# A change to a kernel

A Trainium2 kernel in Tile. Each change is traced through the code before it is run; then its result is given, and at the end why.

## The inputs

From the reference program:

~~~python
D_MODEL = 1024
BATCH = 1
SEQ = 256
DEPTH = 1
MIX_WIDTH = D_MODEL
FNET_WIDTH = MIX_WIDTH // 2
FNET_GROUPS = 4
FNET_GROUP_DIM = FNET_WIDTH // FNET_GROUPS
HEAD_DIM = 64
N_Q_HEADS = (MIX_WIDTH - FNET_WIDTH) // HEAD_DIM
N_KV_HEADS = 2
GQA_GROUP = N_Q_HEADS // N_KV_HEADS
ATTN_WIDTH = N_Q_HEADS * HEAD_DIM
KV_WIDTH = N_KV_HEADS * HEAD_DIM
IN_WIDTH = FNET_WIDTH + ATTN_WIDTH + 2 * KV_WIDTH
D_FF = 2752
GRID_W = 64
AXIS_DIM = HEAD_DIM // 2
ROPE_THETA = 10000.0
Q_BLOCK = 128
EPS = 1e-6
DEPTH_2 = 2
N_A = DEPTH_2 // 2
N_B = DEPTH_2 - N_A
CONV_W = 3
N_HEADS = 8
HEAD_DIM_2 = D_MODEL // N_HEADS
BLOCK = 256
TOPK = 3
Q_CHUNK = 32
ROT_DIM = HEAD_DIM_2 // 4
ROPE_THETA_2 = 500000.0
MEM_LEN = 256
MEM_HEADS = 4
MEM_HEAD_DIM = D_MODEL // MEM_HEADS
D_FF_2 = ((8 * D_MODEL + 3 * 256 - 1) // (3 * 256)) * 256
_drawn_inputs = setup_inputs
def setup_inputs(seed=0):
    out = dict(first_inputs(seed))
    for name, value in second_inputs(seed + 1).items():
        if name != "x":
            out[name + "_2"] = value
    return out
def setup_inputs(seed=0):
    import zlib
    import numpy as np
    out = dict(_drawn_inputs(seed))
    spreads = {}
    factors = {'fnet_b': 2.73,
     'q_norm': 8.0,
     'k_norm': 8.0,
     'norm_mem_2': 8.0,
     'norm_memkv_2': 8.0,
     'norm_ffn_2': 3.566,
     'norm_final_2': 2.799,
     'kv_norm_2': 8.0}
    for name, (base, spread) in spreads.items():
        noise = np.random.default_rng([zlib.crc32(name.encode()), seed]).standard_normal(out[name].shape)
        drawn = base * np.exp(spread * noise) if base else spread * noise
        out[name] = __import__('jax').numpy.asarray(drawn.astype(out[name].dtype))
    for name, factor in factors.items():
        out[name] = (out[name] * factor).astype(out[name].dtype)
    return out
~~~

## The kernel

This version passes the check below. Parts that the changes do not touch are left out, as marked.

~~~python
import fractions
import math
from contextlib import ExitStack
import numpy as np
import concourse.bass as bass
import concourse.tile as tile
from concourse import mybir
F32 = mybir.dt.float32
F32R = mybir.dt.float32r
BF16 = mybir.dt.bfloat16
I32 = mybir.dt.int32
AF = mybir.ActivationFunctionType
ALU = mybir.AluOpType
AX = mybir.AxisListType
PSUM = bass.MemoryType.PSUM
P = 128
T = 256
D = 1024
KB = D // P
EPS = 1e-6
NEG = -3.0e38
MM, AT, FB = 4, 3, 1
TB, WR, WS = 6, 6, 4
WARM, WARM_AFTER = 32, 200
HOLD = 0.5
TCK = dict()
# ... lines 27 to 32 left out
INS = [
# ... lines 34 to 39 left out
def shape_constants():
# ... lines 41 to 49 left out
    inv = inv.astype(np.float32)
    rows = np.repeat(np.arange(4, dtype=np.float32), 64)
    cols = np.tile(np.arange(64, dtype=np.float32), 4)
    ang = np.stack([rows[:, None] * inv[None, :], cols[:, None] * inv[None, :]], 1).astype(np.float64)
    cs, sn = np.cos(ang), np.sin(ang)
    tab = np.stack([np.stack([cs, cs], 2), np.stack([sn, -sn], 2)], 1)
    c["rope1"] = tab.reshape(256, 128).astype(np.float32)
    c["invf"] = np.array([float.fromhex(v) for v in INV_FREQ_2], np.float32).reshape(1, 16)
    k = np.arange(128)
    c["causal"] = np.where(k[None, :] <= k[:, None], 0.0, NEG).astype(np.float32)
    c["ident"] = np.eye(128, dtype=np.float32)
    return c
ENGINES = ("sync", "tensor", "vector", "scalar", "gpsimd")
DMA_NS_PER_BYTE = 1.0 / 360.0
TABLES = {AF.Silu: 1, AF.Exp: 2, AF.Sin: 3}
class Buf:
    def __init__(self, plan, pool, shape, dt, tag, bufs, psum):
        self.plan, self.pool, self.shape, self.dt, self.tag, self.bufs, self.psum = plan, pool, shape, dt, tag, bufs, psum
        self.key = tag
        self.parts = shape[1] if not psum and len(shape) > 2 and shape[1] <= 4 else 1
        self.writer = [None] * self.parts
        self.readers = [[] for _ in range(self.parts)]
        self.tile = None
        self.ops = 0
        self.turn = None
        self.slot = self.first = None
    def view(self):
        return View(self, self.plan.proto(self.shape, self.dt), (), None)
    def place(self):
        if self.tile is None:
            tag = f"{self.tag}_{self.slot}"
            self.tile = self.pool.tile(list(self.shape), self.dt, name=self.plan.name(tag), tag=tag, bufs=1)
        return self.tile
class View:
    def __init__(self, buf, ap, chain, part):
        self.buf, self.ap, self.chain, self.part = buf, ap, chain, part
        self.shape, self.dtype = ap.shape, ap.dtype
    def _then(self, name, *a, **k):
        part = self.part
        if name == "__getitem__" and not self.chain and self.buf.parts > 1 and isinstance(a[0], tuple) and len(a[0]) > 1:
            part = a[0][1]
        return View(self.buf, getattr(self.ap, name)(*a, **k), self.chain + ((name, a, k),), part)
    def __getitem__(self, i):
        return self._then("__getitem__", i)
    def rearrange(self, p, **k):
        return self._then("rearrange", p, **k)
    def to_broadcast(self, s):
        return self._then("to_broadcast", s)
    def bitcast(self, dt):
        return self._then("bitcast", dt)
    def parts(self):
        r = range(self.buf.parts)
        if self.part is None:
            return r
        return (self.part,) if isinstance(self.part, int) else r[self.part]
    def real(self):
        ap = self.buf.place()
        for name, a, k in self.chain:
            ap = getattr(ap, name)(*a, **k)
        return ap
class Op:
    __slots__ = ("i", "eng", "method", "args", "kw", "preds", "succs", "wait", "ready", "dur", "done", "allocs", "bufs", "prio",
                 "table", "nbytes", "start")
def free_size(v):
    n = 1
    for x in v.shape[1:]:
        n *= x
    return n
class Engine:
    def __init__(self, plan, name):
        self.plan, self.name = plan, name
    def __getattr__(self, method):
        def call(*args, **kw):
            self.plan.record(self.name, method, args, kw)
        return call
class Plan:
    def __init__(self, nc):
        import concourse.bacc as bacc
        self.real = nc
        self.scratch = bacc.Bacc("TRN2", target_bir_lowering=False, num_devices=1)
        self.protos = {}
        self.ops = []
        self.n = 0
        self.offset = 0
        self.queues = {}
        for e in ENGINES:
            setattr(self, e, Engine(self, e))
    def name(self, s):
        self.n += 1
        return f"{s}_{self.n}"
    def proto(self, shape, dt):
        k = (tuple(shape), str(dt))
        if k not in self.protos:
            self.protos[k] = self.scratch.dram_tensor(f"proto{len(self.protos)}", tuple(shape), dt, kind="ExternalInput").ap()
        return self.protos[k]
    def tile(self, pool, shape, dt, tag, bufs, psum=False):
        return Buf(self, pool, tuple(shape), dt, tag, bufs, psum).view()
    def cost(self, op, outs, ins):
        o = outs[0] if outs else None
        e, m = op.eng, op.method
        if m == "dma_start":
            return {"sync": 565, "scalar": 667, "gpsimd": 1050}[e]
        n = free_size(o)
        psum = any(v.buf.psum for v in ins)
        if e == "tensor":
            if m == "transpose":
                return 109
            rate = 4.0 if ins[1].dtype == F32 else 4.0 if ins[1].dtype == F32R and n < 256 else 1.0
            return max(rate * n / 2.4, 107 if rate > 1 else 0) + 2.3
        if e == "scalar":
            t = (51 if psum else 93) + n / 1.2
            for k in ("scale", "bias", "accum_out"):
                t += 93 if isinstance(op.kw.get(k), View) else 0
            return t
        if e == "gpsimd":
            return 300 + 165 * n if n <= 32 else 200 + 2 * n
        if m == "tensor_reduce":
            n = free_size(ins[0])
        fast = m in ("tensor_copy", "tensor_scalar") and not psum
        t = 68 + n / (1.92 if fast else 0.96)
        if m in ("tensor_scalar", "scalar_tensor_tensor") and len(ins) > (1 if m == "tensor_scalar" else 2):
            t += 62
        return t + (8 * n if m == "reciprocal" else 0)
    def record(self, eng, method, args, kw):
        op = Op()
        op.i, op.eng, op.method, op.args, op.kw = len(self.ops), eng, method, args, kw
        vs = [a for a in list(args) + list(kw.values()) if isinstance(a, View)]
        first = args[0]
        outs = [first] if isinstance(first, View) else []
        if isinstance(kw.get("accum_out"), View):
            outs.append(kw["accum_out"])
        ins = [v for v in vs if not any(v is o for o in outs)]
        op.preds, op.succs, op.allocs = {}, [], []
        op.prio = op.i + self.offset
        op.table = TABLES.get(args[2], 0) if method == "activation" else 0
        op.nbytes = 0
        if method == "dma_start":
            v = (outs or ins)[0]
            op.nbytes = v.shape[0] * free_size(v) * 4
        op.dur = self.cost(op, outs, ins)
        def after(p):
            if p is not None and p is not op:
                op.preds[p.i] = p
        for v in ins:
            for k in v.parts():
                after(v.buf.writer[k])
                v.buf.readers[k].append(op)
        for v in outs:
            b = v.buf
# ... lines 199 to 204 left out
            for k in v.parts():
                after(b.writer[k])
                for p in b.readers[k]:
                    after(p)
                b.writer[k], b.readers[k] = op, []
        op.bufs = {id(v.buf): v.buf for v in vs}
        for b in op.bufs.values():
            b.ops += 1
        self.ops.append(op)
    def latency(self, a, b):
        if a.method == "dma_start":
            return 0
        if a.eng == b.eng:
            return 0 if a.eng == "tensor" else 130
        if b.eng == "tensor":
            return 250
        return {"tensor": 197, "vector": 130, "scalar": 148, "gpsimd": 75}.get(a.eng, 100)
    def schedule(self):
        import heapq
        ops = self.ops
        for op in ops:
            op.wait, op.ready = len(op.preds), 0.0
            for p in op.preds.values():
                p.succs.append(op)
        free = {k: list(range(q[0])) for k, q in self.queues.items()}
        turn = {k: 0 for k in self.queues}
        pending = {e: [] for e in ENGINES}
        avail = {e: [] for e in ENGINES}
        until = {e: 0.0 for e in ENGINES}
        events = [0.0]
        frees = []
        dma_free, table = 0.0, 0
        left = {}
        last = {}
        for op in ops:
            if not op.wait:
                heapq.heappush(pending[op.eng], (0.0, op.prio, op.i))
        count = 0
        order = []
        parked = {}
        early = {k: set() for k in self.queues}
        def open_for(b):
            return len(free[b.key]) > b.turn - turn[b.key] - sum(t < b.turn for t in early[b.key])
        def unpark(key):
            for x in parked.pop(key, ()):
                heapq.heappush(avail[x.eng], (x.prio, x.i))
        while events:
            now = heapq.heappop(events)
            while events and events[0] <= now:
                heapq.heappop(events)
            while frees and frees[0][0] <= now:
                b = heapq.heappop(frees)[-1]
                free[b.key].append(b.slot)
                unpark(b.key)
            moved = True
            while moved:
                moved = False
                for e in ENGINES:
                    if until[e] > now:
                        continue
                    p, a = pending[e], avail[e]
                    while p and p[0][0] <= now:
                        _, pr, i = heapq.heappop(p)
                        heapq.heappush(a, (pr, i))
                    op = None
                    while a:
                        op = ops[heapq.heappop(a)[1]]
                        for b in op.bufs.values():
                            if b.slot is None and (b.first is not op or not open_for(b)):
                                parked.setdefault(b.key, []).append(op)
                                op = None
                                break
                        if op is not None:
                            break
                    if op is None:
                        continue
                    if op.dur > 500 and e in ("vector", "scalar"):
                        soon = [r for r, pr, _ in p if pr < op.prio and r < now + HOLD * op.dur]
                        if soon:
                            heapq.heappush(a, (op.prio, op.i))
                            heapq.heappush(events, min(soon))
                            continue
                    moved = True
                    for b in op.allocs:
                        b.slot = free[b.key].pop(0)
                        early[b.key].add(b.turn)
                        while turn[b.key] in early[b.key]:
                            early[b.key].remove(turn[b.key])
                            turn[b.key] += 1
                        unpark(b.key)
                    dur = op.dur
                    if op.table and op.table != table:
                        dur += 1283
                        table = op.table
                    op.start = now
                    until[e] = now + dur
                    op.done = now + dur
                    if op.nbytes:
                        dma_free = max(dma_free, now + 1150) + op.nbytes * DMA_NS_PER_BYTE
                        op.done = dma_free + 900
                    heapq.heappush(events, until[e])
                    order.append(op)
                    count += 1
                    for b in op.bufs.values():
                        k = id(b)
                        left[k] = left.get(k, b.ops) - 1
                        last[k] = max(last.get(k, 0.0), op.done)
                        if not left[k]:
                            heapq.heappush(frees, (last[k] + 150, count, b.turn, b.tag, b))
                            heapq.heappush(events, last[k] + 150)
                    for s in op.succs:
                        s.wait -= 1
                        s.ready = max(s.ready, op.done + self.latency(op, s))
                        if not s.wait:
                            heapq.heappush(pending[s.eng], (s.ready, s.prio, s.i))
                            heapq.heappush(events, s.ready)
        assert count == len(ops), (count, len(ops))
        self.time = max(op.done for op in order)
        return order
    def issue(self, order):
        real = lambda a: a.real() if isinstance(a, View) else a
        for op in order:
            f = getattr(getattr(self.real, op.eng), op.method)
            f(*[real(a) for a in op.args], **{k: real(v) for k, v in op.kw.items()})
class Norm:
    def __init__(self, X, r, rb, post=()):
        self.X, self.r, self.rb, self.post = X, r, rb, list(post)
def halves(pairs):
    return [(h[:, i], l[:, i]) for h, l in pairs for i in range(2)]
class Net:
    def __init__(self, ctx, tc, d, c, out, dbg=None, upto=99):
        self.tc, self.nc, self.d, self.c, self.out, self.dbg = tc, Plan(tc.nc), d, c, out, dbg or {}
        self.upto = upto
        pool = lambda name, **k: ctx.enter_context(tc.tile_pool(name=name, bufs=1, **k))
        self.cst = pool("cst")
        self.xp = pool("xp")
        self.hp = pool("hp")
        self.wp = pool("wp")
        self.tp = pool("tp")
        self.kp = pool("kp")
        self.ps = pool("ps", space=PSUM)
        self.first, self.lows, self.filled = [], [], {}
    def new(self, pool, shape, dt, tag, bufs=1, psum=False):
        return self.nc.tile(pool, shape, dt, tag, bufs, psum)
    def const(self, shape, tag, dt=F32):
        return self.new(self.cst, shape, dt, tag)
    def bank(self, tag, bufs):
        return self.new(self.ps, [P, 2, T], F32, tag, bufs, True)
    def mm(self):
        return self.bank("mm", MM)
    def at(self):
        return self.bank("at", AT)
    def h(self, shape=(P, 2, T), dt=F32):
        return self.new(self.hp, shape, dt, "h", 23)
    def t(self, shape=(P, 2, T), dt=F32):
        return self.new(self.tp, shape, dt, "t", TB)
    def s(self, shape, dt=F32):
        tag, bufs = ("s8", 24) if int(np.prod(shape[1:])) <= 8 else ("s32", 8)
        return self.new(self.tp, shape, dt, tag, bufs)
    def copy(self, o, i, scale=None):
        if scale is None:
            self.nc.scalar.activation(o, i, AF.Copy)
        else:
            self.nc.scalar.activation(o, i, AF.Copy, scale=scale)
    def tt(self, o, a, b, op):
        self.nc.vector.tensor_tensor(o, a, b, op)
    def stt(self, o, a, s, b, op0, op1):
        self.nc.vector.scalar_tensor_tensor(o, a, s, b, op0=op0, op1=op1)
    def split(self, src, shape=(P, 2, T)):
        hi, lo = self.h(shape, F32R), self.h(shape, F32R)
        self.copy(hi, src)
        self.tt(lo, src, hi.bitcast(F32), ALU.subtract)
        return hi, lo
    def mm3(self, o, wh, wl, xh, xl, start, stop):
        mm = self.nc.tensor.matmul
        mm(o, wh, xh, start=start, stop=False, skip_group_check=True)
        mm(o, wl, xh, start=False, stop=False, skip_group_check=True)
        mm(o, wh, xl, start=False, stop=stop, skip_group_check=True)
    def row2(self, rb):
        return rb[:, None, :].to_broadcast([P, 2, T])
    def turn(self, o, i):
        self.nc.tensor.transpose(o, i, self.ident)
    def piece(self, k, *parts):
        return self.parted(*(self.first.pop(0) if self.first else self.load(k, *parts)))
    def low(self, f):
        n = len(self.nc.ops)
        r = f()
        self.lows += self.nc.ops[n:]
        return r
    def end_low(self):
        for op in self.lows:
            op.prio += len(self.nc.ops) - self.low_from
        self.lows = []
    def fill(self, form, src, c0, X, tag):
        nc = self.nc
        pieces = []
        for k0, m in self.chunks(KB):
            pieces.append((k0, m) + self.parted(*self.load(m, (src[k0 * P:(k0 + m) * P], c0, T)), tags=("fh", "fl"), bufs=2))
        def products():
            ps = self.new(self.ps, [P, 2, T], F32, "fb", FB, True)
            n = 0
            for k0, m, wh, wl in pieces:
                for i in range(2):
                    c = slice(i * P, (i + 1) * P)
                    for k in range(m):
                        xh, xl = X[k0 + k]
                        n += 1
                        if form == "b":
                            self.mm3(ps[:, i], wh[:, k, c], wl[:, k, c], xh, xl, n == 1, n == 2 * KB)
                        else:
                            self.mm3(ps[:, i], xh[:, c], xl[:, c], wh[:, k], wl[:, k], n == 1, n == 2 * KB)
            hi, lo = (self.new(self.kp, [P, 2, T], F32R, tag + a) for a in "hl")
            self.copy(hi, ps)
            self.tt(lo, ps, hi.bitcast(F32), ALU.subtract)
            return hi, lo
        return self.low(products)
# ... lines 421 to 433 left out
    def parted(self, raw, full, rest, at, tags=("wh", "wl"), bufs=None):
        hi, lo = (self.new(self.wp, [P, 4, T], F32R, t, bufs or WS) for t in tags)
        regions = [(slice(None), slice(0, full))] + ([(slice(0, rest), full)] if rest else [])
        for p, b in regions:
            self.copy(hi[p, b, :at], raw[p, b, :at])
        for p, b in regions:
            self.tt(lo[p, b, :at], raw[p, b, :at], hi[p, b, :at].bitcast(F32), ALU.subtract)
        return hi, lo
    def chunks(self, nk):
        for k0 in range(0, nk, 4):
            yield k0, min(4, nk - k0)
    def form_b(self, parts, X, offs=(0, 128), chunks=None):
        ps = self.mm()
        nk, n = len(X), 0
        if not isinstance(parts, list):
            parts = [parts]
        for k0, m in chunks or self.chunks(nk):
            wh, wl = self.piece(m, *[(src[k0 * P:min((k0 + m) * P, src.shape[0])], c0, nc) for src, c0, nc in parts])
            for i, o in enumerate(offs):
                for k in range(m):
                    xh, xl = X[k0 + k]
                    p = slice(0, xh.shape[0])
                    n += 1
                    self.mm3(ps[:, i], wh[p, k, o:o + P], wl[p, k, o:o + P], xh, xl, n == 1, n == len(offs) * nk)
        return ps
    def form_a(self, src, c0, X):
        ps = self.mm()
        n = 0
        for k0, m in self.chunks(KB):
            wh, wl = self.piece(m, (src[k0 * P:(k0 + m) * P], c0, T))
            for t in range(2):
                for k in range(m):
                    xh, xl = (a[:, t * P:(t + 1) * P] for a in X[k0 + k])
                    n += 1
                    self.mm3(ps[:, t], xh, xl, wh[:, k], wl[:, k], n == 1, n == 2 * KB)
        return ps
# ... lines 470 to 483 left out
    def square(self, o, src, q, gain):
        if gain is None:
            self.nc.scalar.activation(o, src, AF.Square)
        else:
            for i in range(2):
                self.nc.scalar.activation(o[:, i], src[:, i], AF.Square, scale=gain[:, 2 * q + i:2 * q + i + 1])
    def stat(self, st, q, src, gain=None):
        if q == 0:
            acc = self.new(self.tp, [P, 2, T], F32, "acc", 3)
            self.square(acc, src, q, gain)
            return acc
        o = self.t()
        self.square(o, src, q, gain)
        self.tt(st, st, o, ALU.add)
        if q == 3:
            self.tt(st[:, 0], st[:, 0], st[:, 1], ALU.add)
        return st
    def meansq(self, st):
        ps = self.at()
        for t in range(2):
            self.nc.tensor.matmul(ps[:, 0, t:t + 1], st[:, 0, t * P:(t + 1) * P], self.rdim, start=t == 0, stop=t == 1,
                                  skip_group_check=True)
        return ps[:, 0, :2]
    def pow_m05(self, o, i, n):
        self.nc.gpsimd.tensor_tensor(o, i, self.mhalf[:, :n], ALU.pow)
    def rstd(self, v):
        e = self.s([P, 2])
        self.nc.vector.tensor_scalar(e, v, EPS, None, op0=ALU.add)
        r = self.new(self.tp, [P, 2], F32, "r", 6)
        self.pow_m05(r, e, 2)
        return r
    def bcast(self, r):
        ps = self.at()
        for t in range(2):
            self.turn(ps[:, 0, t * P:(t + 1) * P], r[:, t:t + 1].to_broadcast([P, P]))
        rb = self.new(self.tp, [P, T], F32, "rb", 4)
        self.copy(rb, ps[:, 0])
        return rb
    def warm(self):
        z = self.new(self.tp, [P, P], BF16, "z16")
        self.nc.vector.memset(z, 0.0)
        ps = self.mm()
        for _ in range(WARM):
            self.nc.tensor.matmul(ps[:, 0, :P], z, z, start=True, stop=True, skip_group_check=True)
            self.nc.ops[-1].prio += WARM_AFTER
            self.nc.ops[-1].dur = 107
    def setup(self):
        nc, d, c = self.nc, self.d, self.c
        cst = self.cst
        self.warm()
        self.ident = self.const([P, P], "ident")
        nc.scalar.dma_start(self.ident, c["ident"])
        xr = []
        for q in range(4):
            raw = self.h()
            xr.append(raw)
            nc.sync.dma_start(raw, d["x"][0, :, q * T:(q + 1) * T].rearrange("(t p) c -> p t c", p=P))
            if q == 0:
                g0 = self.const([8, P], "g0")
                nc.scalar.dma_start(g0, d["ffn1_norm"].rearrange("(a b) -> a b", b=P))
            if q in (0, 1):
                self.first.append(self.load(2, (d["ffn1_w_gate"][2 * q * P:2 * (q + 1) * P], 0, T)))
        self.rdim = self.const([P, 1], "rdim", F32)
        nc.vector.memset(self.rdim, 1.0 / D)
        self.mhalf = self.const([P, 32], "mhalf", F32)
        nc.vector.memset(self.mhalf, -0.5)
        nc.scalar.activation(self.new(self.tp, [P, 1], F32, "warm"), self.mhalf[:, :1], AF.Silu)
        ps = self.at()
        nc.tensor.transpose(ps[:, 0, :8], g0, self.ident[:8, :8])
        self.g_ffn1 = self.const([P, 8], "g_ffn1", F32)
        nc.vector.tensor_copy(self.g_ffn1, ps[:, 0, :8])
        X, self.xps = [], []
        for q in range(4):
            ps = self.at()
            for i in range(2):
                for t in range(2):
                    self.turn(ps[:, i, t * P:(t + 1) * P], xr[q][:, t, i * P:(i + 1) * P])
            X.append(self.xg(q, ps, self.g_ffn1))
            self.xps.append(ps)
        self.cur = Norm(halves(X), None, None)
        lst = ["mix_norm", "ffn2_norm", "final_norm", "norm_mix_2", "norm_mem_2", "norm_memkv_2", "norm_ffn_2",
               "norm_final_2", "kv_norm_2", "conv_w_2", "fnet_b"]
        sz = {n: int(np.prod(d[n].shape)) // P for n in lst}
        self.gcol = {}
        groups, used = [[], []], [0, 0]
        for n in lst:
            g = 0 if used[0] + sz[n] <= P else 1
            groups[g].append((n, used[g]))
            used[g] += sz[n]
        self.gcols = []
        for g in range(2):
            col = self.const([P, used[g]], f"gcol{g}", F32)
            self.gcols.append((col, groups[g]))
            for n, o in groups[g]:
                self.gcol[n] = col[:, o:o + sz[n]]
    def setup_rest(self):
# ... lines 580 to 605 left out
        self.tt(self.g_joint, self.gcol["final_norm"], self.gcol["norm_mix_2"][:, 0:8], ALU.mult)
    def out_proj(self, src, X, scale, nxt):
        for q in range(4):
            ps = self.form_b((src, q * T, T), X)
            x = self.x[q]
            if scale is None:
                self.tt(x, ps, x, ALU.add)
            else:
                tmp = self.t()
                self.tt(tmp, ps, self.row2(scale), ALU.mult)
                self.tt(x, x, tmp, ALU.add)
            nxt.feed(q)
        self.cur = nxt.finish()
    def ffn(self, gate, up, down, F, nxt, half, first=False):
        n = self.cur
        H = []
        whole = F // T * T
        def act(ps):
            g = self.t()
            self.tt(g, ps, self.row2(n.rb), ALU.mult)
            s = self.t()
            self.nc.scalar.activation(s, g, AF.Silu)
            return s
# ... lines 629 to 661 left out
        def __init__(self, net, gains):
            self.net, self.gains = net, gains
            self.X = [[] for _ in gains]
            self.st = None
        def feed(self, q):
            net = self.net
            for i, g in enumerate(self.gains):
                self.X[i].append(net.xg(q, net.x[q], g, "h" if i else "x"))
            self.st = net.stat(self.st, q, net.x[q])
        def finish(self):
            net = self.net
            r = net.rstd(net.meansq(self.st))
            rb = net.bcast(r)
            ns = [Norm(halves(X), r, rb) for X in self.X]
            return ns[0] if len(ns) == 1 else ns
    class JointNext(Next):
        def __init__(self, net):
            super().__init__(net, [net.g_joint])
            self.st2 = None
        def feed(self, q):
            super().feed(q)
            self.st2 = self.net.stat(self.st2, q, self.net.x[q], self.net.gcol["final_norm"])
# ... lines 684 to 695 left out
            def post(q):
                if not rb1:
                    rb1.append(net.bcast(r1))
                x = net.x[q]
                for i in range(2):
                    net.stt(x[:, i], x[:, i], net.gcol["final_norm"][:, 2 * q + i:2 * q + i + 1], rb1[0], ALU.mult, ALU.mult)
            return Norm(halves(self.X[0]), r, rb, [lambda q=q: post(q) for q in range(4)])
    def final_ffn_out(self, src, X, r):
# ... lines 704 to 718 left out
        def update(q, t, ps):
            x = xt[t][q // 2][:, q % 2]
            self.stt(x, ps, r[:, t:t + 1], x, ALU.mult, ALU.add)
            junk = self.t((P, T))
            nc.scalar.activation(junk, x, AF.Square, accum_out=part[t][:, q:q + 1])
            self.tt(y[t][q // 2][:, q % 2], x, gb[:, q], ALU.mult)
# ... lines 725 to 739 left out
        for q in range(4):
# ... lines 741 to 744 left out
            def run(t, k0, m, wh, wl):
                for k in range(m):
                    xh, xl = (a[:, t * P:(t + 1) * P] for a in X[k0 + k])
                    n[t] += 1
                    self.mm3(ps[t], xh, xl, wh[:, k], wl[:, k], n[t] == 1 and (own or t == 0), n[t] == nk and (own or t == 1))
            tail = []
            for k0, m in self.chunks(nk):
                wh, wl = self.piece(m, (src[k0 * P:(k0 + m) * P], q * T, T))
                run(0, k0, m, wh, wl)
                if own and nk - k0 <= 4 * WS - 2:
                    tail.append((k0, m, wh, wl))
                else:
# ... lines 757 to 764 left out
    def softmax_T(self, sc, scale, causal=False):
# ... lines 766 to 768 left out
        if causal:
            for t in range(2):
                nc.vector.tensor_reduce(mx[:, t:t + 1], sc[:, t, :nk[t]], AX.X, ALU.max)
        else:
            nc.vector.tensor_reduce(mx, sc, AX.X, ALU.max)
        nb = self.s([P, 2])
        if isinstance(scale, float):
            nc.vector.tensor_scalar(nb, mx, -scale, None, op0=ALU.mult)
            scs = [scale, scale]
        else:
            self.stt(nb, mx, -1.0, scale, ALU.mult, ALU.mult)
            scs = [scale[:, 0:1], scale[:, 1:2]]
        sm = self.s([P, 2])
        p = self.h()
        for t in range(2):
            nc.scalar.activation(p[:, t, :nk[t]], sc[:, t, :nk[t]], AF.Exp, bias=nb[:, t:t + 1], scale=scs[t],
                                 accum_out=sm[:, t:t + 1])
        rs = self.s([P, 2])
        nc.vector.reciprocal(rs, sm)
        for t in range(2):
            nc.vector.tensor_scalar(p[:, t, :nk[t]], p[:, t, :nk[t]], rs[:, t:t + 1], None, op0=ALU.mult)
        pt = self.at()
        for kt in range(2):
            for t in range(2):
                if kt * P < nk[t]:
                    self.turn(pt[:, kt, t * P:(t + 1) * P], p[:, t, kt * P:(kt + 1) * P])
        if not causal:
            return self.split(pt)
        o = self.h()
# ... lines 798 to 800 left out
    def mixer(self, nxt):
        nc, d, c, cst = self.nc, self.d, self.c, self.cst
        n = self.cur
        X = n.X
        mm = nc.tensor.matmul
        a = self.t((P, T))
        nc.gpsimd.dma_start(a, c["dft_c"])
# ... lines 808 to 816 left out
        rp = self.t((P, 2, 2, 64))
        nc.gpsimd.dma_start(rp, c["rope1"].rearrange("(t p) (a b) -> p t a b", p=P, a=2))
        tabs = []
        for nme in ("q_norm", "k_norm"):
            g = self.t((P, 64))
            nc.gpsimd.dma_start(g, bass.AP(tensor=d[nme].tensor, offset=d[nme].offset, ap=[[0, P], [1, 64]]))
            o = self.const([P, 2, 2, 64], "rope_" + nme, F32)
            self.tt(o.rearrange("p t a b -> p (t a) b"), rp.rearrange("p t a b -> p (t a) b"),
                    g[:, None, :].to_broadcast([P, 4, 64]), ALU.mult)
            tabs.append(o)
        bias = self.gcol["fnet_b"]
        M = [None] * 4
        self.low_from = len(nc.ops)
        wkv = d["mem_w_kv_2"][0]
        fk = self.fill("b", wkv, 0, self.XM[0], "fk")
        def fnet(q, ps):
            gh, gl = self.split(ps)
            st = []
            for g in range(2):
                o = self.mm()
                hi, lo = self.h(dt=F32R), self.h(dt=F32R)
                for t in range(2):
                    tk = slice(t * P, (t + 1) * P)
                    self.mm3(o[:, t], gh[:, g, tk], gl[:, g, tk], dcs[0], dcs[1], t == 0, t == 1)
                for t in range(2):
                    self.copy(hi[:, t], o[:, t], n.r[:, t:t + 1])
                    self.stt(lo[:, t], o[:, t], n.r[:, t:t + 1], hi[:, t].bitcast(F32), ALU.mult, ALU.subtract)
                st.append((hi, lo))
            o = self.mm()
            k = 0
            for g in range(2):
                for t in range(2):
                    for i in range(2):
                        k += 1
                        sl = slice(i * P, (i + 1) * P)
                        self.mm3(o[:, g], st[g][0][:, t, sl], st[g][1][:, t, sl], dss[t][0][:, i], dss[t][1][:, i],
                                 k == 1, k == 8)
            mh, ml = self.split(o)
            o = self.mm()
            hi, lo = self.h(dt=F32R), self.h(dt=F32R)
            for g in range(2):
                self.mm3(o[:, g], fw[0][:, 2 * q + g], fw[1][:, 2 * q + g], mh[:, g], ml[:, g], g == 0, g == 1)
            for g in range(2):
                b = bias[:, 2 * q + g:2 * q + g + 1]
                nc.scalar.activation(hi[:, g], o[:, g], AF.Identity, bias=b)
                self.stt(lo[:, g], o[:, g], b, hi[:, g].bitcast(F32), ALU.add, ALU.subtract)
            M[q] = (hi, lo)
# ... lines 864 to 877 left out
        def rope(raw, nh, tab):
            v = raw.rearrange("p t (a b) -> p t a b", b=64)
            t1, t2 = self.h((P, 2, nh * 64)), self.t((P, 2, nh * 64))
            for i, o in enumerate((t1, t2)):
                self.tt(o.rearrange("p t (a b) -> p t a b", b=64), v,
                        tab[:, :, i][:, :, None, :].to_broadcast([P, 2, nh, 64]), ALU.mult)
            f = lambda a, i: a.rearrange("p t (a h c) -> p (t a) h c", h=2, c=16)[:, :, i]
            for i in range(2):
                self.tt(f(t1, i), f(t1, i), f(t2, 1 - i), ALU.add)
            return t1
        kv = self.form_a(d["w_in"], 1024, X)
        V = []
# ... lines 890 to 912 left out
        def qheads(c0):
            raw, rr = heads(self.form_a(d["w_in"], c0, X), 4)
            rq = self.new(self.tp, [P, 4, 2], F32, "rq", 2)
            nc.vector.tensor_scalar(rq, rr.rearrange("p (t a) -> p a t", t=2), 0.125, None, op0=ALU.mult)
            qr = rope(raw, 4, tabs[0])
            hl = []
            for t in range(2):
                a = self.h((P, 4, 2, 64), F32R)
                v = qr[:, t].rearrange("p (a b) -> p a b", b=64)
                self.copy(a[:, :, 0], v)
                self.tt(a[:, :, 1], v, a[:, :, 0].bitcast(F32), ALU.subtract)
                hl.append(a)
            qT = []
            for i in range(2):
                ps = self.at()
                for b in range(2):
                    for t in range(2):
                        self.turn(ps[:, b, t * P:(t + 1) * P],
                                  hl[t][:, 2 * i + b].rearrange("p a b -> p (a b)").bitcast(F32))
                o = self.h(dt=F32R)
                self.copy(o, ps)
                qT.append(o)
            return qT, rq
        def attend(e, qT, rq):
            o = self.mm()
            for i in range(2):
                for b in range(2):
                    ps = self.at()
                    for t in range(2):
                        for k in range(2):
                            mm(ps[:, t], qT[i][:, b, t * P:(t + 1) * P], kT[k][:, e], start=t == 0 and k == 0,
                               stop=t == 1 and k == 1, skip_group_check=True)
                    ph, pl = self.softmax_T(ps, rq[:, 2 * i + b, :])
                    c = slice(64 - b * 64, 192 - b * 64)
                    for kt in range(2):
                        self.mm3(o[:, i], V[e][0][:, kt, c], V[e][1][:, kt, c], ph[:, kt], pl[:, kt],
                                 i == 0 and b == 0 and kt == 0, i == 1 and b == 1 and kt == 1)
            M[2 + e] = self.split(o)
        attend(0, *qheads(512))
        self.filled[0, 0] = fk + self.low(lambda: self.fill("a", wkv, D, self.XM[0], "fv"))
        qb = qheads(768)
        f0 = self.form_b((d["w_in"], 0, T), X)
        attend(1, *qb)
        fnet(0, f0)
        fnet(1, self.form_b((d["w_in"], T, T), X))
        self.end_low()
        self.out_proj(d["w_out"], halves(M), None, nxt)
    def conv(self, nxt):
        nc, d = self.nc, self.d
        n = self.cur
        rb2 = self.new(self.tp, [P, T], F32, "rb", 4)
        self.tt(rb2, n.rb, n.rb, ALU.mult)
        w = d["conv_w_in_2"][0]
        taps = self.gcol["conv_w_2"]
        Y = []
        for q in range(4):
# ... lines 969 to 977 left out
            for i in range(2):
                j = 2 * q + i
                nc.scalar.activation(g[:, i], z[:, i, 2:], AF.Copy, scale=taps[:, 16 + j:17 + j])
                self.stt(g[:, i], z[:, i, 1:T + 1], taps[:, 8 + j:9 + j], g[:, i], ALU.mult, ALU.add)
                self.stt(g[:, i], z[:, i, 0:T], taps[:, j:j + 1], g[:, i], ALU.mult, ALU.add)
# ... lines 983 to 1007 left out
        self.XM = {}
        self.mem_parts(0)
    def mem_parts(self, l):
        g = self.gcol["norm_memkv_2"][:, l * 8:l * 8 + 8]
        self.XM[l] = halves([self.xg(q, self.memT[q], g, "m") for q in range(4)])
    def mem_attn(self, l, nxt):
        nc, d = self.nc, self.d
        n = self.cur
        wkv = d["mem_w_kv_2"][l]
        if l not in self.XM:
            self.mem_parts(l)
        XM = self.XM[l]
        sc = self.new(self.tp, [P, 2], F32, "r", 6)
        nc.vector.tensor_scalar(sc, n.r, 1.0 / 16, None, op0=ALU.mult)
        O = []
        for h in range(4):
            if (l, h) in self.filled:
                kh, kl, vh, vl = self.filled[l, h]
            else:
                kh, kl = self.split(self.form_b((wkv, h * T, T), XM))
                vh, vl = self.split(self.form_a(wkv, D + h * T, XM))
            qh, ql = self.split(self.form_b((d["mem_w_q_2"][l], h * T, T), n.X))
            ps = self.at()
            for t in range(2):
                tk = slice(t * P, (t + 1) * P)
                for i in range(2):
                    self.mm3(ps[:, t], qh[:, i, tk], ql[:, i, tk], kh[:, i], kl[:, i], t == 0 and i == 0, t == 1 and i == 1)
            ph, pl = self.softmax_T(ps, sc)
            o = self.mm()
            for i in range(2):
                sl = slice(i * P, (i + 1) * P)
                for kt in range(2):
                    self.mm3(o[:, i], vh[:, kt, sl], vl[:, kt, sl], ph[:, kt], pl[:, kt], i == 0 and kt == 0, i == 1 and kt == 1)
            O.append(self.split(o))
        self.out_proj(d["mem_w_o_2"][l], halves(O), None, nxt)
    def rope_tables(self):
        nc, d, c, cst = self.nc, self.d, self.c, self.cst
        pi = self.const([P, 2], "pos_i", I32)
        nc.gpsimd.dma_start(pi, d["positions_2"].rearrange("o (t p) -> p (o t)", p=P))
        pf = self.const([P, 2], "pos_f", F32)
        nc.vector.tensor_copy(pf, pi)
        iv = self.const([P, 16], "invf", F32)
        nc.gpsimd.dma_start(iv, bass.AP(tensor=c["invf"].tensor, offset=c["invf"].offset, ap=[[0, P], [1, 16]]))
        a = self.const([P, 2, 16], "ang", F32)
        for t in range(2):
            nc.vector.tensor_scalar(a[:, t], iv, pf[:, t:t + 1], None, op0=ALU.mult)
        two_pi = 2 * fractions.Fraction(31415926535897932384626433832795028841971693993751, 10 ** 49)
        parts = []
        for _ in range(6):
            e = fractions.Fraction(2) ** (math.floor(math.log2(float(two_pi))) - 11)
            q = math.floor(two_pi / e) * e
            parts.append(float(q))
            two_pi -= q
        shp = [P, 2, 16]
        magic = 1.5 * 2.0 ** 23
        for _ in range(2):
            q = self.s(shp)
            nc.vector.tensor_scalar(q, a, 1.0 / (2.0 * math.pi), magic, op0=ALU.mult, op1=ALU.add)
            k = self.s(shp)
            nc.vector.tensor_scalar(k, q, magic, None, op0=ALU.subtract)
            kh = self.s(shp, F32R)
            nc.vector.tensor_copy(kh, k)
            kl = self.s(shp)
            self.tt(kl, k, kh.bitcast(F32), ALU.subtract)
            for pt in parts:
                for kk in (kh.bitcast(F32), kl):
                    b = self.s(shp)
                    self.stt(b, kk, -pt, a, ALU.mult, ALU.add)
                    a = b
        lim = 3.1415925
        r = self.s(shp)
        nc.vector.tensor_scalar(r, a, lim, -lim, op0=ALU.min, op1=ALU.max)
        m = self.s(shp)
        self.stt(m, r, -1.0, r, ALU.mult, ALU.min)
        m2 = self.s(shp)
        nc.vector.tensor_scalar(m2, m, math.pi / 2, None, op0=ALU.add)
        self.sin2 = self.const(shp, "sin2", F32)
        self.cos2 = self.const(shp, "cos2", F32)
        nc.scalar.activation(self.sin2, r, AF.Sin)
        nc.scalar.activation(self.cos2, m2, AF.Sin)
        cm = self.t((P, P))
        nc.gpsimd.dma_start(cm, c["causal"])
        self.cmask = self.const([P, P], "cmask", BF16)
        nc.vector.tensor_copy(self.cmask, cm)
        self.identb = self.const([P, P], "identb", BF16)
        nc.vector.tensor_copy(self.identb, self.ident)
    def moba(self, nxt):
        nc, d = self.nc, self.d
        mm = nc.tensor.matmul
        nkv, nq = self.cur
        r = nq.r
        def turned(w, c0, X):
            ps = self.form_a(w, c0, X)
            a = self.h()
            for t in range(2):
                self.copy(a[:, t], ps[:, t], r[:, t:t + 1])
            v = a.rearrange("p t (a b) -> p t a b", a=2)[:, :, :, :32].rearrange("p t a (h c) -> p t a h c", h=2)
            tc_, ts_ = self.t((P, 2, 2, 2, 16)), self.t((P, 2, 2, 2, 16))
            for x in range(2):
                tab = lambda b: b[:, :, None, :].to_broadcast([P, 2, 2, 16])
                self.tt(tc_[:, :, :, x], v[:, :, :, x], tab(self.cos2), ALU.mult)
                self.tt(ts_[:, :, :, x], v[:, :, :, x], tab(self.sin2), ALU.mult)
            self.tt(v[:, :, :, 0], tc_[:, :, :, 0], ts_[:, :, :, 1], ALU.subtract)
            self.tt(v[:, :, :, 1], tc_[:, :, :, 1], ts_[:, :, :, 0], ALU.add)
            ps = self.at()
            for i in range(2):
                for t in range(2):
                    self.turn(ps[:, i, t * P:(t + 1) * P], a[:, t, i * P:(i + 1) * P])
            o = self.h()
            self.copy(o, ps)
            return o
        O = []
        def attend(qT, kT, V):
            o = self.mm()
            for i in range(2):
                ps = self.at()
                mm(ps[:, 0, :P], qT[:, i, :P], kT[:, i, :P], start=True, stop=False, skip_group_check=True)
                mm(ps[:, 0, :P], self.identb, self.cmask, start=False, stop=True, skip_group_check=True)
                mm(ps[:, 1], qT[:, i, P:], kT[:, i], start=True, stop=False, skip_group_check=True)
                mm(ps[:, 1, P:], self.identb, self.cmask, start=False, stop=True, skip_group_check=True)
                pT = self.softmax_T(ps, 1.0 / math.sqrt(128), causal=True)
                sl = slice(i * P, (i + 1) * P)
                mm(o[:, i], V[:, 0, sl], pT[:, 0], start=True, stop=False, skip_group_check=True)
                mm(o[:, i, P:], V[:, 1, sl], pT[:, 1, P:], start=False, stop=True, skip_group_check=True)
            O.append(self.split(o))
        for c0 in range(0, D, 256):
            k = turned(d["w_kv_2"], c0, nkv.X)
            ps = self.form_a(d["w_kv_2"], D + c0, nkv.X)
            V = self.h()
# ... lines 1137 to 1140 left out
    def dump(self, name):
        if name in self.dbg:
            for q in range(4):
                self.nc.gpsimd.dma_start(self.dbg[name][q * T:(q + 1) * T].rearrange("(i p) t -> p i t", p=P), self.x[q])
    def build(self):
# ... lines 1146 to 1148 left out
        N = lambda *gs: Net.Next(self, list(gs))
        l = lambda n, i: g[n][:, i * 8:(i + 1) * 8]
        FF = 2816
        gu = d["ffn_w_gu_2"]
        def s0():
            self.ffn(d["ffn1_w_gate"], d["ffn1_w_up"], d["ffn1_w_down"], 2752, N(g["mix_norm"]), True, first=True)
        def s1():
            self.mixer(N(g["ffn2_norm"]))
        def s2():
            self.ffn(d["ffn2_w_gate"], d["ffn2_w_up"], d["ffn2_w_down"], 2752, Net.JointNext(self), True)
        def s3():
            self.rope_tables()
            self.conv(N(l("norm_mem_2", 0)))
        def s4():
            self.mem_attn(0, N(l("norm_ffn_2", 0)))
        def s5():
            self.ffn(gu[0][:, :FF], gu[0][:, FF:], d["ffn_w_down_2"][0], FF,
                     N(g["kv_norm_2"], l("norm_mix_2", 1)), False)
        def s6():
            self.moba(N(l("norm_mem_2", 1)))
        def s7():
            self.mem_attn(1, N(l("norm_ffn_2", 1)))
        def s8():
            self.ffn(gu[1][:, :FF], gu[1][:, FF:], d["ffn_w_down_2"][1], FF, None, False)
# ... lines 1173 to 1180 left out
def kernel(**inputs):
# ... lines 1182 to 1185 left out
    def dram(name, a):
        arrays[name] = a
        return nc.dram_tensor(name, a.shape, mybir.dt.from_np(a.dtype), kind="ExternalInput").ap()
    d = {n: dram(f"in_{n}_dram", np.ascontiguousarray(inputs[n])) for n in INS}
    c = {n: dram(f"const_{n}_dram", a) for n, a in shape_constants().items()}
    out = nc.dram_tensor("out_0_dram", (1, T, D), F32, kind="ExternalOutput").ap()
# ... lines 1192 to 1197 left out
~~~

## The check

Each version is built for the chip and then run in the instruction-level simulator with its race detector on. The run must end, and the outputs must be finite and agree with the reference within bounds. A version can fail by a data race, a semaphore race, a deadlock, NaN or inf, wrong values, a read of memory that it has not written, or a refusal by the build. The simulator fills memory that was never written with NaN and refuses most reads of bytes that still belong to an earlier tile. Tile gives a tile its slot at its first write; tiles of one tag take their slots in the order in which the code first writes them, while other ready work may be reordered; a deadlock over slots is found when the kernel is built. The race detector takes semaphore waits and drains, with what follows from them, as order. Queue order serves between TensorE's matmuls and transposes, except in the row-tile case below; on another engine it does not order a compute instruction's write after an earlier compute instruction's read, whatever the distance. It also counts as data races, when nothing orders them, two engines on one PSUM bank and 32-partition quadrant, reads included; two matmuls from different row tiles of one tiling mode into one bank and quadrant; and two Pool instructions in which different Q7 cores both read or both write the same 16 partitions, the cores being counted from each operand's start partition. A wait on an engine's compute instruction covers its earlier compute instructions. Most reads of SBUF or PSUM bytes last written under another tensor's name are refused, padding included.

## Change 1, to the kernel above

~~~diff
--- before.py
+++ after.py
@@ -60,6 +60,7 @@
     c["ident"] = np.eye(128, dtype=np.float32)
     return c
 ENGINES = ("sync", "tensor", "vector", "scalar", "gpsimd")
+CLOCK_TICK, CLOCK_COLUMNS = 10240 / 3, 3060
 DMA_NS_PER_BYTE = 1.0 / 360.0
 TABLES = {AF.Silu: 1, AF.Exp: 2, AF.Sin: 3}
 class Buf:
@@ -109,7 +110,7 @@
         return ap
 class Op:
     __slots__ = ("i", "eng", "method", "args", "kw", "preds", "succs", "wait", "ready", "dur", "done", "allocs", "bufs", "prio",
-                 "table", "nbytes", "start")
+                 "table", "nbytes", "start", "rows")
 def free_size(v):
     n = 1
     for x in v.shape[1:]:
@@ -183,6 +184,7 @@
         op.prio = op.i + self.offset
         op.table = TABLES.get(args[2], 0) if method == "activation" else 0
         op.nbytes = 0
+        op.rows = args[1].shape[0] if eng == "tensor" else 0
         if method == "dma_start":
             v = (outs or ins)[0]
             op.nbytes = v.shape[0] * free_size(v) * 4
@@ -234,6 +236,7 @@
         events = [0.0]
         frees = []
         dma_free, table = 0.0, 0
+        clock = [-1, 0.0, False]
         left = {}
         last = {}
         for op in ops:
@@ -293,6 +296,13 @@
                             turn[b.key] += 1
                         unpark(b.key)
                     dur = op.dur
+                    if e == "tensor":
+                        tick = int(now // CLOCK_TICK)
+                        if tick != clock[0]:
+                            clock = [tick, 0.0, tick == clock[0] + 1 and clock[1] >= CLOCK_COLUMNS]
+                        clock[1] += 2.4 * (dur - 2.3) * op.rows / P
+                        if not clock[2]:
+                            dur = 2 * (dur - 2.3)
                     if op.table and op.table != table:
                         dur += 1283
                         table = op.table
@@ -380,6 +390,8 @@
         mm(o, wh, xh, start=start, stop=False, skip_group_check=True)
         mm(o, wl, xh, start=False, stop=False, skip_group_check=True)
         mm(o, wh, xl, start=False, stop=stop, skip_group_check=True)
+    def tables(self, func, after):
+        self.nc.scalar.activation(self.s([P, 1]), after, func)
     def row2(self, rb):
         return rb[:, None, :].to_broadcast([P, 2, T])
     def turn(self, o, i):
@@ -526,7 +538,6 @@
         for _ in range(WARM):
             self.nc.tensor.matmul(ps[:, 0, :P], z, z, start=True, stop=True, skip_group_check=True)
             self.nc.ops[-1].prio += WARM_AFTER
-            self.nc.ops[-1].dur = 107
     def setup(self):
         nc, d, c = self.nc, self.d, self.c
         cst = self.cst
@@ -778,7 +789,7 @@
         else:
             self.stt(nb, mx, -1.0, scale, ALU.mult, ALU.mult)
             scs = [scale[:, 0:1], scale[:, 1:2]]
-        sm = self.s([P, 2])
+        sm = self.sm = self.s([P, 2])
         p = self.h()
         for t in range(2):
             nc.scalar.activation(p[:, t, :nk[t]], sc[:, t, :nk[t]], AF.Exp, bias=nb[:, t:t + 1], scale=scs[t],
@@ -826,6 +837,7 @@
             tabs.append(o)
         bias = self.gcol["fnet_b"]
         M = [None] * 4
+        self.tables(AF.Exp, X[0][0][:, :1].bitcast(F32))
         self.low_from = len(nc.ops)
         wkv = d["mem_w_kv_2"][0]
         fk = self.fill("b", wkv, 0, self.XM[0], "fk")
@@ -953,6 +965,7 @@
         qb = qheads(768)
         f0 = self.form_b((d["w_in"], 0, T), X)
         attend(1, *qb)
+        self.tables(AF.Silu, self.sm[:, :1])
         fnet(0, f0)
         fnet(1, self.form_b((d["w_in"], T, T), X))
         self.end_low()
@@ -1017,6 +1030,7 @@
         if l not in self.XM:
             self.mem_parts(l)
         XM = self.XM[l]
+        self.tables(AF.Exp, n.X[0][0][:, :1].bitcast(F32))
         sc = self.new(self.tp, [P, 2], F32, "r", 6)
         nc.vector.tensor_scalar(sc, n.r, 1.0 / 16, None, op0=ALU.mult)
         O = []
@@ -1039,6 +1053,7 @@
                 for kt in range(2):
                     self.mm3(o[:, i], vh[:, kt, sl], vl[:, kt, sl], ph[:, kt], pl[:, kt], i == 0 and kt == 0, i == 1 and kt == 1)
             O.append(self.split(o))
+        self.tables(AF.Silu, self.sm[:, :1])
         self.out_proj(d["mem_w_o_2"][l], halves(O), None, nxt)
     def rope_tables(self):
         nc, d, c, cst = self.nc, self.d, self.c, self.cst
@@ -1096,6 +1111,7 @@
         mm = nc.tensor.matmul
         nkv, nq = self.cur
         r = nq.r
+        self.tables(AF.Exp, nq.X[0][0][:, :1].bitcast(F32))
         def turned(w, c0, X):
             ps = self.form_a(w, c0, X)
             a = self.h()
~~~

### Trace

1. Hunks in order.
- Module constants `CLOCK_TICK, CLOCK_COLUMNS`: used by the plan only.
- `Op.__slots__` gains "rows", and `record` sets `op.rows`.
- `schedule` gains `clock` and stretches TensorE durations.
- `Net.tables(func, after)`: one ScalarE activation into a fresh `self.s([P, 1])`, tag s8, 24 slots.
- `warm` loses its fixed `dur = 107`.
- `softmax_T` keeps `sm` as `self.sm`.
- `tables` calls: Exp in `mixer`, before `low_from`; Silu after `attend(1, *qb)`; Exp and Silu in `mem_attn`; Exp in `moba`.
No PSUM tile, matmul operand or hand-written semaphore changes.

2. Does `args[1].shape[0] if eng == "tensor"` always exist? Printed TensorE calls include `mm(o, wh, xh, ...)`, `transpose(o, i, self.ident)` and `matmul(ps, z, z, ...)`. Argument 1 is a View in each, and View sets `self.shape`. For `r[:, t:t + 1].to_broadcast([P, P])` it is 128, and for `g0` it is 8. The slot name is declared, so the assignment is legal. Any TensorE call in left-out lines is unseen. Closed for the printed code.

3. The clock by hand. It starts as [-1, 0.0, False]. The first TensorE op at a small `now` gives tick 0, and the list becomes [0, 0.0, 0 == 0 and 0.0 >= 3060], so False. The right-hand side reads the old list before rebinding. A warm matmul costs 128/2.4 + 2.3 = 55.6, so 128 columns are added and `dur = 2 * 53.3 = 106.7`, nearly the removed 107. After 3060 columns in one tick, the next consecutive tick is True and durations stay as costed. A skipped tick returns to False. `clock` is a plain local used in the loop body of `schedule`, outside the nested functions, so no scoping error arises. `dur` stays positive: the cost is at least n/2.4 + 2.3. The stated period agrees with the Trainium skill's TensorE page, 4096 cycles at 1.2 GHz, or 3413 ns. These numbers choose an issue order and place no wait.

4. Can the new issue order alter an accumulation? `form_b` starts a bank only at `n == 1`. `record` makes each writer follow `b.writer[k]`, and a PSUM Buf has `parts` 1, so all matmuls into one bank form a chain in recorded order. The start matmul stays first and the other half's groups find cleared bits. Row tiles of a partial K block keep their recorded order too, and Tile places every semaphore from the issued instructions. The order change touches no value.

5. Can the new order deadlock over slots? `open_for` demands `len(free) > b.turn - turn - early`. An op allocating out of turn therefore leaves a free slot for every unallocated earlier turn. With 24 s8 slots, turn 10 and a candidate at turn 13, the test needs more than 3 free. The lowest unissued op has its turn next, and any buffer taken early left it a slot. Progress then depends only on the recorded order fitting its slots, whatever the durations. The order issued into Tile then reuses tag `s8_<slot>` only after the earlier holder's last op was issued, since `left` must reach zero. The lines that set `turn` and `first` are left out (199 to 204), so this rests on the printed rule.

6. Does any added call lengthen a life past the slot count? The Exp calls read `X[0][0]`, `n.X[0][0]` and `nq.X[0][0]`. Each is an operand of later products (`form_a(d["w_in"], c0, X)`, `form_b(..., n.X)`), or, for `nq` in the partly left-out `moba`, of a query projection that is not printed. The read at the function's start adds no live time where the later use is printed, and any early end for `nq.X` is already past the Norm that made it. `self.sm` lives until the Silu load, past its `reciprocal`, holding one of 24 s8 slots for at most some recorded ops of one call. The output tile has one op, so `left` drops to 0 at once and its slot returns. Closed.

7. Is each `after` written first, under its own name? `self.sm[:, :1]` follows the last `softmax_T`. `sm` has shape [P, 2], `parts` is 1, and its recorded writer is the second Exp's `accum_out`, itself chained behind the first. So the read waits for both. In `mixer` the last call is e = 1, i = 1, b = 1; in `mem_attn` it is h = 3. The X views are made by `xg` and are F32R pairs or alike; `h[:, i]` then `[:, :1]` then `bitcast(F32)` is a [128, 1] read. `real` replays the chain that `_then` records. `part` was set by the first subscript, so the dependency falls on that half only.

8. Operand legality: the output is [128, 1] fp32 in SBUF, the input is [128, 1] fp32 in SBUF, with immediate scale and bias. ScalarE reads and writes SBUF. The call is positional, so `args[2]` is the function and `TABLES.get` works. A dead output has an existing precedent in form at `AF.Silu` on `mhalf[:, :1]`, but that input is a constant -0.5, so values need their own step.

9. Are the values safe? The Exp input is x times gain at token 0, features 0 to 127, not multiplied by `r`. exp overflows fp32 above about 88. In `mixer` the gain `mix_norm` is not scaled by the factors. In `moba` neither is `norm_mix_2`. In `mem_attn` the gain `norm_mem_2` carries 8.0, so x must exceed about 11 in one of 128 features. For l = 0, x was just normalised by `final_norm` and had the conv product added, so that is unlikely. For l = 1 x also holds two more residual blocks and `moba`, whose V carries `kv_norm_2` times 8. The residual size depends on weight draws that are not printed. An overflow would put inf into an unread s8 tile.

10. Does such a value reach an output? The tile has no reader, and its slot's next holder is fully written before it is read. Outputs stay finite. Only a check on intermediate writes would object, and only if x is large. This remains possible, not shown.

11. Can the dummy loads corrupt functions? Per the Trainium skill's ScalarE page, the back end puts a table load before each activation that needs one, so extra activations cannot leave a wrong set active. `fnet` after the Silu uses Identity and Copy. A scheduled reordering costs time only.

12. Weighing: the plan hunks change order only, and the chains in `record` plus `open_for` hold order and slots. The riskiest new access is the Exp on unnormalised X in `mem_attn(1)`; its dead output closes it for results, though an inf on the way is a residual risk. A late read of `self.sm` is closed by `writer` and by `left`. The forecast is that the version passes.

Verdict before the run: it passes the check (chance of passing: 80 in 100).

### Result

The version produced NaN or inf.

~~~text
NonfiniteError: dt.float32@xh0_0_1915_11924_set:[[512, 128], [1, 1]]_acted has 29 nonfinite elements, 22.65625%
~~~

## Trying a fix

Steps 9 and 10 found it: the message's `_acted` value is likely an added Exp's result on an unnormalised `xh0_0` column, with 29 of 128 elements nonfinite. The argument in `tables` must stay bounded for every call, so a tiny scale there covers all five.

~~~diff
--- before.py
+++ after.py
@@ -392,5 +392,5 @@
         mm(o, wh, xl, start=False, stop=stop, skip_group_check=True)
     def tables(self, func, after):
-        self.nc.scalar.activation(self.s([P, 1]), after, func)
+        self.nc.scalar.activation(self.s([P, 1]), after, func, scale=1e-12)
     def row2(self, rb):
         return rb[:, None, :].to_broadcast([P, 2, T])
~~~

With the scale, any finite operand below about 8.8e13 gives an Exp near 1 and a Silu near 0, so every dead output is finite. The operand is still read, so its ordering and the function choice stay. A float scale is already used elsewhere and takes no tile or slot. The remaining risk is a second fault hidden behind the first, in the new issue order or slot use; that seems small. Chance of passing: 88 in 100.

The patched version passed the check.

The run confirms that bounding the argument in `tables` cures the fault for the check; it was not run on a chip. It gives up no part of the change. The forecast's "below about 8.8e13 gives an Exp near 1" is false: at 8.8e13 the argument is 88 and Exp is about 1.65e38, finite; near 1 needs operands far below 1e12. Reading `xh0_0` as an X column rests on the left-out `xg`.

## Why change 1 failed

ScalarE computes `func(scale * in + bias)`, as the Trainium skill's ScalarE page gives it, and an fp32 exp overflows above about 88.7. An activation added only to load a table still evaluates live data. The real softmax passes its negated scaled maximum as `bias=nb[:, t:t + 1]`, and before the change nothing in the printed code took Exp of X. The result has no reader, so by the code no nonfinite value reaches the output.

On a chip. Only the checker objects to this; by the code and the pages no harm to the result on a chip follows (not run).

The trace in hindsight. Steps 9 and 10 found the hazard but set no bound on it, and the forecast of step 12 was false. Step 9 named the right line and threshold, then closed on "that is unlikely" for the first layer and left the later ones to weight draws that are not printed. Step 10 said "Only a check on intermediate writes would object", and step 12 dismissed it as "a residual risk", although the check's list names NaN or inf as a failure.

The printed code gave enough to rank this first: `factors` has `'norm_mem_2': 8.0`, `tables` set no scale, and X is deliberately unnormalised, since `Norm` carries `r` separately. The magnitude of x was not printed, so the step needed a guard that holds without it, and passed with none. The patched version supplies one by the scale. The message does not say which of the Exp calls overflowed.

To carry over. When an added activation exists only to load a table, bound its argument over the actual input, including scaled gains, or, for a function that is finite near 0 such as Exp or Silu, force it small with a zero or tiny scale. A result nobody reads can still fail a check on nonfinite intermediates.
